# A change to a kernel

A Trainium2 kernel in raw Bass. Each change is traced through the code before it is run; then its result is given, and at the end why.

## The inputs

From the reference program:

~~~python
D_MODEL = 1024
BATCH = 1
SEQ = 256
DEPTH = 2
N_MEM = 256
EPS = 1e-6
NEG_INF = -1e30
Q_BLOCK = 128
DIFF_HEADS = 8
DIFF_QK_DIM = 64
DIFF_V_DIM = 2 * DIFF_QK_DIM
DIFF_QK_WIDTH = 2 * DIFF_HEADS * DIFF_QK_DIM
DIFF_WIDTH = DIFF_HEADS * DIFF_V_DIM
DIL_GROUPS = ((128, 1), (512, 4), (2048, 16))
N_DIL_GROUPS = len(DIL_GROUPS)
DIL_HEADS = 4
DIL_HEAD_DIM = 128
DIL_WIDTH = DIL_HEADS * DIL_HEAD_DIM
DIL_QKV_WIDTH = N_DIL_GROUPS * DIL_WIDTH
MEM_HEADS = 4
MEM_HEAD_DIM = 128
MEM_WIDTH = MEM_HEADS * MEM_HEAD_DIM
N_BRANCH = 3
REL_BUCKETS = 32
REL_MAX_DIST = 1024
N_BIAS_HEADS = DIFF_HEADS + N_DIL_GROUPS * DIL_HEADS
IN_SIZES = (DIFF_QK_WIDTH, DIFF_QK_WIDTH, DIFF_WIDTH, DIFF_WIDTH,
            DIL_QKV_WIDTH, DIL_QKV_WIDTH, DIL_QKV_WIDTH, DIL_WIDTH,
            MEM_WIDTH, MEM_WIDTH, N_BRANCH * D_MODEL)
N_IN = sum(IN_SIZES)
DEPTH_2 = 4
N_MIXERS = 3
HEAD_DIM = 64
RMS_EPS = 1e-6
SWA_Q_HEADS = D_MODEL // HEAD_DIM
SWA_KV_HEADS = SWA_Q_HEADS // 4
def setup_inputs(seed=0):
    out = dict(first_inputs(seed))
    for name, value in second_inputs(seed + 1).items():
        if name != "x":
            out[name + "_2"] = value
    return out
def setup_inputs(seed=0):
    import zlib
    import numpy as np
    out = dict(_drawn_inputs(seed))
    spreads = {}
    factors = {'g_norm': 3.313,
     'g_mem': 8.0,
     'swa_sinks_2': 8.0,
     'gla_b_gate_2': 5.036,
     'gla_head_norm_2': 5.271}
    for name, (base, spread) in spreads.items():
        noise = np.random.default_rng([zlib.crc32(name.encode()), seed]).standard_normal(out[name].shape)
        drawn = base * np.exp(spread * noise) if base else spread * noise
        out[name] = __import__('jax').numpy.asarray(drawn.astype(out[name].dtype))
    for name, factor in factors.items():
        out[name] = (out[name] * factor).astype(out[name].dtype)
    return out
~~~

## The kernel

This version passes the check below. Parts that the changes do not touch are left out, as marked.

~~~python
import math
from contextlib import ExitStack
import numpy as np
import concourse.bass as bass
from concourse import mybir
F32 = mybir.dt.float32
F32R = mybir.dt.float32r
ALU = mybir.AluOpType
ACT = mybir.ActivationFunctionType
AXX = mybir.AxisListType.X
P = 128
D = 1024
# ... lines 13 to 21 left out
LOOK = 4
# ... lines 23 to 34 left out
def constants():
# ... lines 36 to 39 left out
    oh = (bucket(rel)[None, :] == np.arange(32)[:, None]).astype(np.float32)
# ... lines 41 to 136 left out
        self.ps, self.S, self.W = ps, S, W
# ... lines 138 to 141 left out
        self.ps, self.S, self.W = s.ps[:, k, :], s.S[:, 520 * k:520 * k + 514], s.W[:, 768 * k:768 * k + 512]
        self.ps_free, self.S_free, self.W_free = s.ps_free, s.S_free, s.W_free
class TA:
    def __init__(self, hi, lo):
        self.hi, self.lo = hi, lo
        self.tok = [[[], []] for _ in range(8)]
        self.tok_hi = [[[], []] for _ in range(8)]
        self.free = [[] for _ in range(8)]
    def write(self, b0, nb, toks, ts=(0, 1), hi=None):
# ... lines 151 to 156 left out
    def waits(self, b0, nb):
        return [t for b in range(b0, b0 + nb) for t in self.free[b]]
class Sub:
    def __init__(self, A, b0):
        self.A, self.b0 = A, b0
# ... lines 162 to 164 left out
    def waits(self, b, n):
        return self.A.waits(self.b0 + b, n)
# ... lines 167 to 183 left out
class Memory:
    def __init__(self, nc, ctx, I, C, out):
        def sb(name, shape, dt=F32):
            return ctx.enter_context(nc.sbuf_tensor(name, shape, dt))
        self.I, self.C, self.out = I, C, out
# ... lines 189 to 191 left out
        self.X = sb("X", [P, 2, D])
# ... lines 193 to 206 left out
        self.rmem = sb("rmem", [P, 2])
# ... lines 208 to 210 left out
        self.S = [sb(f"S{j}", [P, 1040]) for j in range(2)]
# ... lines 212 to 216 left out
        self.scratch = nc.dram_tensor("bias_scratch", (20, P, 512), F32, kind="Internal").ap()
def cseg(w, r0, nk, segs):
    res, at = [], 0
# ... lines 220 to 225 left out
def layer1_pieces(I, l):
# ... lines 227 to 230 left out
    def mkv(l):
        for u in range(2):
            add(("mkv", l, u), I["w_mem_kv"][l], D, [(u * 512, 512)])
    if l == 0:
        mkv(0)
        mkv(1)
# ... lines 237 to 298 left out
def spread(main, extra, skip, end):
# ... lines 300 to 303 left out
    for i, m in enumerate(main):
# ... lines 305 to 321 left out
class Order:
    def __init__(self, M, tally, eng):
        self.M, self.e, self.at, self.up = M, Engine(eng), tally.at, tally.up
        self.HT, self.OT = TA(M.HTh, M.HTl), TA(M.OTh, M.OTl)
        self.slots = [Slot(M.AB[j], M.S[j], M.W[j]) for j in range(2)]
        for j, sl in enumerate(self.slots):
            sl.j = j
        self.gfree, self.gheld, self.gage = [[] for _ in range(4)], [False] * 4, [0] * 4
        self.pfree, self.pbusy = [[] for _ in range(NB)], [False] * NB
        self.smn, self.nid = 0, 0
        self.pend, self.live, self.place, self.age = [], [None] * 2, list(self.slots), 0
        self.stream = weight_stream(M.I)
        self.piece, self.half, self.halves, self.adaq, self.held, self.steps = 0, 0, [], [], 0, 0
# ... lines 335 to 341 stand in the diff
        self.later, self.rests, self.early, self.soon, self.seats = [], [], None, [], False
        self.seat, self.clk, self.loose = None, {"PE": 0, "DVE": 0, "ACT": 0}, []
        self.afree, self.aheld, self.bclk = [[] for _ in range(4)], [False] * 4, [0] * 8
    def h_none(self, *a):
        pass
    h_load = h_memset = h_piece = h_split = h_rest = h_ada = h_ada_sum = h_mm = h_mm1 = h_none
    h_copy = h_silu = h_tanh = h_gate = h_square = h_rstd = h_mean = h_pow = h_rows = h_none
    h_tr = h_affine = h_split_tr = h_cols = h_lam = h_btab = h_bias = h_addx = h_resid = h_none
    h_mod_T = h_xa = h_gu0 = h_gu0_tr = h_amod = h_narrow = h_rope = h_kvT = h_none
    h_gu = h_down = h_down1 = h_end = h_none
    h_diff = h_mem = h_dil = h_four = h_bring = h_w16 = h_sel = h_foxz = h_gla = h_mask = h_identr = h_fin = h_glaz = h_none
    def new(self, sem):
        self.nid += 1
        return sem, self.nid
    def gbank(self):
        if self.seats:
            g = min((self.bclk[g], self.gage[g], g) for g in range(4) if not self.gheld[g])[2]
            self.gage[g], self.bclk[g] = max(self.gage) + 1, max(self.bclk[g], self.clk["PE"]) + 0.7
            return g
        g = min((self.gage[g], g) for g in range(4) if not self.gheld[g])[1]
        self.gage[g] = max(self.gage) + 1
        return g
    def smc(self, n):
        if self.smn % SM + n > SM:
            self.smn += SM - self.smn % SM
        a = self.smn % SM
        self.smn += n
        return self.M.sm[:, a:a + n]
    def blk(self, n):
        return Blk(self, n)
    def mk_blk(self, n):
        def fits():
            return any(not any(self.pbusy[k:k + n]) for k in range(NB - n + 1)) and (
                self.pbusy.count(False) >= n + 2 or not self.busy())
        if self.seats and self.busy() and not fits():
            self.advance(lambda: fits() or not self.busy())
        return Blk(self, n)
    def busy(self):
        return bool(self.pend) or bool(self.loose) or any(x is not None for x in self.live)
    def spend(self, engine, us, ready=0):
# ... lines 382 to 385 left out
    def bank_free(self, b):
        return self.gfree[b] if b < 4 else self.afree[b - 4]
# ... lines 388 to 392 left out
    def hand_back(self, b, free, at):
        self.bclk[b] = at
        if b < 4:
            self.gfree[b], self.gheld[b] = free, False
# ... lines 397 to 407 left out
    def advance(self, done=None):
        while done is None or not done():
# ... lines 410 to 416 left out
            for u in [u for u in self.live if u is not None] + self.loose:
                engine, what, kc, us, after = u["ops"][u.s]
                if what in ("pv", "y") and not u["there"](what) or what == "tr" and u.kind == "bring" and not u["there"]():
                    continue
                at, bank = max(u["ends"][u.s if after < 0 else after] + (self.slack if engine == "PE" else 0.1), self.clk[engine]), None
# ... lines 422 to 449 left out
            {"four": self.four, "bring": self.bring, "gla": self.gla, "fin": self.fin, "mem": self.mem, "dil": self.dil,
# ... lines 451 to 520 left out
        self.soon = [x for x in self.soon if x[0] > 0]
# ... lines 522 to 525 left out
    def fetch(self):
# ... lines 527 to 541 left out
        elif kind == "w":
# ... lines 543 to 546 left out
            if self.early:
                self.early -= 1
# ... lines 549 to 561 left out
        done = ("ve_ada", p.ada)
# ... lines 563 to 575 left out
    def urgent(self):
        for k, (_, n, _) in enumerate(self.halves):
# ... lines 578 to 595 left out
    def rest(self):
        for p in self.rests:
            self.rest1(p)
        self.rests = []
    def refill(self, n=LOOK + 1):
        while len(self.halves) < n and self.held + len(self.halves) < NSPL and self.piece < len(self.stream):
            self.fetch()
    def take(self, key, ahead=True):
        if ahead:
            self.refill()
        elif not self.halves:
            self.refill(1)
# ... lines 608 to 614 left out
    def give(self, n, used):
        self.held -= 1
        self.spl_free[n % NSPL] = [used]
    def ada_sums(self, age=6):
        while self.adaq and self.steps - self.adaq[0][4] >= age and not all(self.gheld):
            l, u, b, acc, _ = self.adaq.pop(0)
            g = self.gbank()
            summed, m = ("pe_ada", (l, u)), ("ve_mod", (l, u))
            self.h_ada_sum(g, b, acc, self.gfree[g], summed, l, u, m)
            b.release([summed])
            self.gfree[g] = [m]
            if u == 11:
                self.h_amod(l, m, ("ve_mod", (l, "a")))
                self.modq.append(l)
    def mod_rows(self):
        l = self.modq.pop(0)
        g, b = self.gbank(), self.mk_blk(1)
        tr, have = self.new("pe_tr"), self.new("ac_tr")
        self.h_mod_T(g, b, l, self.gfree[g], ("ve_mod", (l, "a")), tr, have)
        self.gfree[g] = [have]
        self.mod_ev[l] = self.load("POOL", f"mod{l}", self.M.mrows[l], b.a[0:64, 0:P], [have])
        b.release([self.mod_ev[l]])
    def mod_row(self, l, c):
        while l not in self.mod_ev:
            if not self.modq:
                self.ada_sums(0)
            self.mod_rows()
        b, src = self.mk_blk(4), self.M.mrows[l, c:c + 8, :].rearrange("c p -> (c p)")
        b.tok = [self.load("POOL", f"mr{l}_{c}", b.a, src.unsqueeze(0).to_broadcast([P, D]), b.w + [self.mod_ev[l]])]
        return b
    def modulated(self, l, jn):
        return Norm(self, self.mod_row(l, 48 + 8 * jn), self.mod_row(l, 24 * jn))
    def gemm(self, A, b0, key, K, modes, evac):
        if self.seats:
            self.advance(lambda: self.gheld.count(False) > 2)
        gs, nk = [], K // P
        for _ in range(2):
            gs.append(self.gbank())
            self.gheld[gs[-1]] = True
        for kk in range(0, nk, 2):
            end = kk == nk - 2
            n, lo = self.take(key)
# ... lines 657 to 662 stand in the diff
            if kk == 2 and self.deferred:
                self.deferred.pop()()
            if kk % 4 == 2:
                if end:
                    for b in range(b0, b0 + nk):
                        A.free[b] = [used]
                    for g in range(modes == "TT", 2):
                        self.evacuate(gs[g], evac, g, used)
                self.ada_sums()
            if kk == 4 and self.modq:
                self.mod_rows()
            self.tick()
        return used
    def evacuate(self, b, evac, g, full):
        self.gfree[b], self.gheld[b], self.gage[b] = evac(g, self.M.GB[b], full), False, max(self.gage) + 1
        self.bclk[b] = max(self.clk["PE"] + 0.7, self.clk["ACT"])
    def ev_copy(self, blk):
        def f(g, ps, full):
            done = self.new("ac_ev")
            self.spend("ACT", 0.62, self.clk["PE"])
            self.h_copy(blk.a[:, g * 512:g * 512 + 512], ps[:, :], full, blk.w, done)
            blk.tok = blk.tok + [done]
            return [done]
        return f
# ... lines 687 to 691 left out
        done = self.new("ve_ev")
        self.spend("DVE", 0.7, self.spend("ACT", 0.62, self.clk["PE"]))
        self.h_silu(blk.a[:, g * 512:g * 512 + 512], ps[:, :], full, blk.w, self.new("ac_ev"), done)
        blk.tok = blk.tok + [done]
        return [done]
    def load(self, queue, name, dst, src, waits=()):
        ev = (name, "in")
        self.h_load(queue, ev, dst, src, waits)
        return ev
    def mean(self, t, N):
        q, done = self.smc(1), self.new("ve_n")
        self.h_mean(q, N.n4[:, 2 * t:2 * t + 1], N.n4[:, 2 * t + 1:2 * t + 2], N.sq[t], done)
        return q, done
    def rstd(self, q, have, r=None):
        r = self.smc(1) if r is None else r
        done = self.new("po_r")
        self.h_pow(q, r, have, done)
        return r, done
    def square(self, N, t, u, src, ready, tmp):
        done = self.new("ac_sq")
        self.h_square(tmp, src, ready, N.n4[:, 2 * t + u:2 * t + u + 1], done)
        N.sq[t].append(done)
        tmp.release([done])
    def times_gain(self, N, t, u, src, ready):
        if N.row[t] is None:
            N.row[t] = self.mk_blk(4)
        c, done = slice(u * 512, u * 512 + 512), self.new("ve_n")
        self.h_xa(N.row[t].a[:, c], src, N.A.a[:, c], ready, N.A.tok + N.row[t].w, done)
        N.row[t].tok = N.row[t].tok + [done]
    def row_gain(self, name, src, queue="POOL"):
        b = self.mk_blk(4)
        b.tok = [self.load(queue, name, b.a, src.unsqueeze(0).to_broadcast([P, D]), b.w)]
        return b
    def rstd_of(self, ss, n, mult, ready):
        ms, r = self.smc(n), self.smc(n)
        mean, done = self.new("ve_n"), self.new("po_r")
        self.h_rstd(ss, ms, r, n, mult, ready, mean, done)
        return r, done
    def tr4(self, src, ready):
        g, tr = self.gbank(), self.new("pe_tr")
        self.h_tr(g, src, ready, self.gfree[g], tr)
        return g, tr
    def affine(self, t, c, g, tr, scol, bcol, ctok, hn=False):
        tmp, have = self.mk_blk(2), self.new("ac_tr" if c else "ve_tr")
        self.h_affine(g, tmp, c, hn, scol, bcol, tr, ctok, have)
        self.gfree[g] = [have]
        return tmp, have
    def split_tr(self, t, c, g, dst, tmp, have, const=1.0):
        hi, lo = self.new("ac_tr"), self.new("ve_tr")
        src = (self.M.GB[g][:, :] if tmp is None else tmp.a).rearrange("p (k q) -> p k q", k=4)
        self.h_split_tr(dst.hi[:, 4 * c:4 * c + 4, t * P:t * P + P], dst.lo[:, 4 * c:4 * c + 4, t * P:t * P + P],
                        src, const if tmp is None else None, have, dst.waits(4 * c, 4), hi, lo)
        if tmp is None:
            self.gfree[g] = [lo]
        else:
            tmp.release([lo])
        dst.write(4 * c, 4, [lo], (t,), [hi])
    def to_T(self, src, ready, dst, scol=None, bcol=None, const=1.0, ctok=(), nk=8, hn=False):
        for t in range(2):
            for c in range(nk // 4):
# ... lines 752 to 755 left out
                self.split_tr(t, c, g, dst, tmp, have, const)
        return [tr]
    def turn(self, last, make, head):
        head.ahead = False
        self.early = 2
# ... lines 761 to 772 left out
        self.rest()
        self.early = None
# ... lines 775 to 779 left out
        for i in range(n):
            self.refill()
            head(1, i)
    def normed(self, N):
        def make(t):
            self.xtok[t] = N.nx[t] + N.sq[t]
            q, have = self.mean(t, N)
            self.rest()
            self.refill(4 + t)
# ... lines 789 to 791 left out
            row, done = N.row[t], [self.new("ve_n"), self.new("ve_n")]
            for c in range(2):
                w = slice(c * 512, c * 512 + 512)
                if N.B is None:
                    self.h_rows(row.a[:, w], self.M.X[:, t, w], r, N.A.a[:, w], ALU.mult, [tr] + N.nx[t] + N.A.tok + row.w,
                                done[c])
                else:
                    self.h_rows(row.a[:, w], row.a[:, w], r, N.B.a[:, w], ALU.add, [tr] + row.tok + N.B.tok, done[c])
# ... lines 800 to 803 left out
            def part(c):
# ... lines 805 to 807 left out
                return lambda: self.split_tr(t, c, g, self.HT, None, tr)
            return part
        return make
    def apart(self, A, key, evac):
        return Apart(self, A, key, evac)
# ... lines 813 to 820 stand in the diff
        zero = self.new("ve_set")
        self.h_memset(vr, 0.0, zero)
        rows = ((0, 64, I["norm_gain_2"].rearrange("l j (a p) -> (l j a) p", p=P)),
                (64, 72, I["c_2"].rearrange("l (a p) -> (l a) p", p=P)),
                (72, 74, I["gla_head_norm_2"].rearrange("l (a p) -> (l a) p", p=P)))
        for r0, r1, src in rows:
            tvr = ("vr", r0)
            self.h_load("SP", tvr, vr[r0:r1, :], src, [zero])
# ... lines 829 to 838 stand in the diff
        ohb = self.mk_blk(4)
        rbb = self.mk_blk(3)
        oh, dmk, rbt = ohb.a[0:32, 0:512], ohb.a[0:20, 512:1024], rbb.a[0:32, 0:20]
        toh = self.load("POOL", "oh", oh, C["onehot"])
        tdm = self.load("POOL", "dm", dmk, C["dilmask"])
        trb = self.load("POOL", "rb", rbt, I["rel_bias"])
        self.tconst = self.new("ve_set")
        self.h_memset(M.ones[:, :], 1.0, self.new("ve_set"))
        self.h_memset(M.mhalf[:, :], -0.5, self.tconst)
        self.tid, self.tidr = tid, self.new("ac_set")
        self.h_identr(tid, self.tidr)
# ... lines 850 to 884 stand in the diff
        if n and "bias" not in u.kw:
            if len(self.bias_at) < n:
                return False
            self.get_bias(u)
        return True
    def no_bias(self, u, free):
        for r, _ in u["bias"]:
            self.bias_free[r] = free
# ... lines 893 to 903 left out
    def diff(self, u, what, kc, b):
# ... lines 905 to 908 left out
        elif what == "max":
            u["nm"], u["su"], u["rc"], u["r1"] = self.smc(4), self.smc(4), self.smc(4), self.smc(2)
            u["ss"], u["rs2"] = self.smc(2), self.smc(2)
# ... lines 912 to 934 left out
    def mem(self, u, what, kc, b):
        sl, B, h = u["sl"], u["B"], u["h"]
        self.grasp(u, what, kc, b)
        if what == "max":
            u["nm"], u["su"], u["nm2"], u["rc"] = (self.smc(2) for _ in range(4))
# ... lines 940 to 961 left out
    def dil(self, u, what, kc, b):
        sl, B, h = u["sl"], u["B"], u["h"]
        self.grasp(u, what, kc, b)
        if what == "max":
            u["nm"], u["su"], u["rc"] = self.smc(1), self.smc(1), self.smc(1)
# ... lines 967 to 1016 left out
    def fin(self, u, what, kc, b):
        end = u["ends"][-1]
        if what == "pv":
            u["b"]["pv", 0] = b
            self.hold(b)
            u["ss"], u["rs2"] = self.smc(2), self.smc(2)
# ... lines 1023 to 1028 left out
        elif what == "y":
            self.hand_back(u["b"]["pv", 0], [u.ev("ve", "y")], end)
            out = u["out"]
            out["ready"].append(u.ev("ve", "y"))
            if len(out["ready"]) == 2:
                ops = [("PE", "tr", 0, 0.5, 0), ("ACT", "hi", 0, 0.9, 1), ("DVE", "lo", 0, 0.9, 2)]
                for t in range(2):
# ... lines 1036 to 1063 stand in the diff
                self.split_tr(t, c, g, self.OT, None, tr)
                if t and c:
                    memb.release([tr])
            return f
        self.soon += [[1 + 2 * t + c, mem1(t, c)] for t in range(2) for c in range(2)]
        self.mkvb[0]["v"] = self.mk_blk(4)
        self.gemm(self.HT, 0, ("mkv", 0, 1), D, "TT", self.ev_copy(self.mkvb[0]["v"]))
        make = self.normed(N)
        part = [make(0), make(1)]
        self.soon += [[1 + 2 * t + c, lambda t=t, c=c: part[t](c)()] for t in range(2) for c in range(2)]
        B = [self.mk_blk(4), self.mk_blk(4)]
        self.gemm(self.OT, 0, ("mkv", 1, 0), D, "FF", self.ev_copy(B[0]))
        self.gemm(self.OT, 0, ("mkv", 1, 1), D, "TT", self.ev_copy(B[1]))
        return B
    def layer1_head(self, l):
        b4 = self.mk_blk(4)
        return b4, self.apart(self.HT, ("dil", l, 0, 3), self.ev_copy(b4))
    def layer1(self, l):
        M, I = self.M, self.M.I
        HT, OT, gemm = self.HT, self.OT, self.gemm
        if l == 0:
            self.xtok = [[self.tx], [self.tx]]
# ... lines 1086 to 1090 left out
            self.parked = [self.load("POOL", f"kv{i}", M.kvs[i], b.a, b.tok) for i, b in enumerate(kv1)]
            for i, b in enumerate(kv1):
                b.release([self.parked[i]])
        else:
            b4 = self.b4
            self.mkvb = [{"k": self.mk_blk(4), "v": self.mk_blk(4)}]
            for i, b in enumerate(self.mkvb[0].values()):
                b.tok = [self.load("POOL", f"kvb{i}", b.a, M.kvs[i], b.w + [self.parked[i]])]
        B = self.mkvb[0]
# ... lines 1100 to 1107 stand in the diff
        ops = [("PE", "lg", 0, 0.95, -1), ("DVE", "max", 0, 0.9, -1), ("ACT", "exp", 0, 1.0, -1), ("DVE", "w", 0, 0.9, -1),
               ("PE", "tr", 0, 0.5, -1), ("ACT", "cp", 0, 0.62, -1), ("PE", "pv", 0, 0.9, -1), ("DVE", "o", 0, 0.45, -1)] + tail
        for h in range(4):
            self.pend.append(self.queue("mem", ("mem", l, h), ops, self.clk["PE"] + 0.7, h=h, B=B, st=st,
                                        there=lambda what: True))
        sts = [st]
        for pr in range(2):
            b1 = self.mk_blk(4)
            gemm(HT, 0, ("dil", l, pr, 0), D, "FF", self.ev_copy(b1))
            b2 = self.mk_blk(4)
            gemm(HT, 0, ("dil", l, pr, 1), D, "FF", self.ev_copy(b2))
            b3 = self.mk_blk(4)
            gemm(HT, 0, ("dil", l, pr, 2), D, "FF", self.ev_copy(b3))
            if pr:
                b4 = self.mk_blk(4)
                gemm(HT, 0, ("dil", l, pr, 3), D, "TT", self.ev_copy(b4))
            b5 = self.mk_blk(4)
            copy5, silu5 = self.ev_copy(b5), self.ev_silu(b5)
            gemm(HT, 0, ("dil", l, pr, 4), D, "TF",
# ... lines 1127 to 1144 left out
        for hf in range(2):
            vb = self.mk_blk(4)
            gemm(HT, 0, ("diff", l, hf, 2), D, "TT", self.ev_copy(vb))
            gb = self.mk_blk(4)
            gemm(HT, 0, ("diff", l, hf, 3), D, "TT", self.ev_silu(gb))
            kb = self.mk_blk(4)
            gemm(HT, 0, ("diff", l, hf, 1), D, "FF", self.ev_copy(kb))
            qb = self.mk_blk(4)
            gemm(HT, 0, ("diff", l, hf, 0), D, "FF", self.ev_copy(qb))
# ... lines 1154 to 1163 left out
        def gate_of(i, u):
# ... lines 1165 to 1171 left out
            gemm(HT, 0, ("gate", l, i, u), D, "TT", ev)
            return gb
        def y_of(key, b0, K, u, gb, first):
# ... lines 1175 to 1190 left out
            gemm(OT, b0, key, K, "TT", ev)
# ... lines 1192 to 1204 left out
        N = Norm(self, self.row_gain("gn1", I["g_norm"][1]) if l == 0 else None)
        def resid(u):
            return lambda t, ps, full: self.residual(None, u, t, ps[:, :], full, N, l == 0 and u * t == 1)
        def merge(t):
            self.refill(4 + t)
            self.rest()
            def part(c):
# ... lines 1212 to 1214 left out
                return lambda: self.split_tr(t, c, g, HT, None, tr, 0.5)
            return part
        self.turn(ya.both(), merge, self.apart(HT, ("wo", l, 0), resid(0)))
# ... lines 1218 to 1242 left out
    def residual(self, gb, u, t, ps, full, N, late=False):
# ... lines 1244 to 1262 left out
        M, j = self.M, l // 3
# ... lines 1264 to 1347 left out
        src = wb.a[:, 0:P].rearrange("p (c n) -> p c n", n=16)
# ... lines 1349 to 1363 left out
        M, V, R, st = self.M, [self.glaV, None], [None, None], {"n": [0, 0]}
# ... lines 1365 to 1375 left out
        self.gfree[g] = [("ve_gla", 0)]
# ... lines 1377 to 1437 left out
        M, vb, st = self.M, [self.foxv, None], {"t": [], "n": [0, 0]}
# ... lines 1439 to 1445 left out
        self.gfree[g] = [("ve_fox", 0)]
# ... lines 1447 to 1460 left out
        done = []
# ... lines 1462 to 1495 left out
    def out_proj(self, l, end):
# ... lines 1497 to 1517 left out
        N = self.modulated(l, 1)
# ... lines 1519 to 1543 left out
    def ffn_head(self, l):
# ... lines 1545 to 1553 left out
        return self.apart(self.HT, ("gu", l, 0), ev)
    def ffn(self, l):
        M, OT = self.M, self.OT
        acc_free = self.slots[0].ps_free + self.slots[1].ps_free
        act, made = self.ffn0
        def act_T():
            g, tr = self.gbank(), self.new("pe_tr")
            self.h_gu0_tr(g, act, made, self.gfree[g], tr)
# ... lines 1562 to 1565 left out
            self.gfree[g] = [lo]
            OT.write(0, 2, [lo])
        self.deferred.append(act_T)
        def down(v):
            b0 = 2 * (v % 4)
            for kc in range(2):
                n, lo = self.take(("dn", l, v))
                used = ("pe_w", n)
                self.h_down(b0 + kc, n % NSPL, lo, acc_free if v == 0 and kc == 0 else [], v == 0 and kc == 0, used)
                self.give(n, used)
                OT.free[b0 + kc] = [used]
        for v in range(1, 11):
            b0 = 2 * (v % 4)
            tmp = self.mk_blk(4)
            keep = {}
            def ev(g, ps, full):
# ... lines 1582 to 1586 left out
                self.h_gu(1, ps[:, :], full, tmp, None, keep["g"], u, (b0, OT.waits(b0, 2)), hi, lo, v == 10)
                OT.write(b0, 2, [lo])
                keep["r"] = [lo]
                return [u]
            self.gemm(self.HT, 0, ("gu", l, v), D, "FF", ev)
# ... lines 1592 to 1594 left out
            if v == 7 and l in (0, 1):
                w = M.I[("gla_w_in_2", "fox_w_in_2")[l]][0][:, 3072:3088]
                self.narrow_load(w, ("w16a", "w16b")[l])
                if l == 1:
                    self.selb = self.mk_blk(1)
                    self.tsel = self.load("POOL", "sel", self.selb.a[:, 0:16], M.C["foxsel"], self.selb.w)
# ... lines 1601 to 1605 left out
            if v == 8:
                N = self.modulated(l + 1, 0) if l < 3 else Norm(self, self.row_gain("fn", M.I["final_norm_2"]))
# ... lines 1608 to 1639 left out
        stored = []
        for t in range(2):
            for f in last[0] if t == 0 else last[1] + last[2]:
                f()
            for u, d in enumerate(self.final_norm(t, N, N.A, lambda u: yb.a[:, t * D + u * 512:t * D + u * 512 + 512])):
                stored.append(self.load("SP", f"out{t}{u}", M.out[0][t * P:t * P + P, u * 512:u * 512 + 512],
                                        yb.a[:, t * D + u * 512:t * D + u * 512 + 512], [d]))
        return stored
    def run(self):
        M = self.M
        self.setup()
        for l in range(2):
            self.layer1(l)
        for l in range(4):
            end = (self.swa_layer, self.gla_layer, self.fox_layer)[l % 3](l)
# ... lines 1655 to 1661 stand in the diff
    def both(self):
        return [[lambda t=t, i=i: self(t, i) for i in ks] for t, ks in ((0, range(4)), (1, range(3)), (1, (3,)))]
    def __call__(self, t, i):
        o = self.o
        if t == 0:
            self.ns.append(o.take(self.key, self.ahead))
        if i == 0:
            if o.seats:
                o.advance(lambda: o.gheld.count(False) > 1)
            self.g = o.gbank()
            o.gheld[self.g] = True
        n, lo = self.ns[i]
        done = (("pe_first", "pe_w")[t], n)
        o.h_mm1(self.A, 2 * i, n % NSPL, lo, t, self.g, i == 0, i == 3, o.gfree[self.g], done)
        o.spend("PE", 1.36)
        if t:
# ... lines 1678 to 1680 left out
            if o.seats:
                o.refill()
# ... lines 1683 to 1685 left out
class Blk:
# ... lines 1687 to 1695 left out
        self.tok = []
    def release(self, toks):
        for j in range(self.k, self.k + self.n):
            self.o.pbusy[j] = False
            self.o.pfree[j] = list(toks)
class Norm:
    def __init__(self, o, A, B=None):
        self.n4, self.A, self.B, self.nx, self.sq, self.row = o.smc(4), A, B, [[], []], [[], []], [None, None]
class Seat:
    def __init__(self, o):
        a = o.M.bias_t[:, :, :].rearrange("p r c -> p (r c)")
        self.S, self.W = a[:, 0:1024], a[:, 1024:2304]
        self.S_free = self.W_free = [x for r in o.bias_free for x in r]
class TensorE(Order):
# ... lines 1710 to 1713 left out
    def h_mm(self, A, kb, s, lo, modes, gs, start, end, free, used, first):
        e, M = self.e, self.M
# ... lines 1716 to 1719 left out
        if modes == "TT":
# ... lines 1721 to 1732 left out
            mm.then_inc(*self.up(used))
# ... lines 1734 to 1751 left out
        mm.then_inc(*self.up(used))
    def h_mm1(self, A, kb, s, lo, t, g, start, end, free, done):
        e, M = self.e, self.M
# ... lines 1755 to 1769 left out
        e, M = self.e, self.M
# ... lines 1771 to 1778 left out
        e, M = self.e, self.M
# ... lines 1780 to 1785 left out
        e, M = self.e, self.M
# ... lines 1787 to 1793 left out
    def h_cols(self, g, g2, vr, ab, ready, trs, tcols, tadb, th, tanh, tc8):
        e, M = self.e, self.M
        for t in ready:
            e.wait_ge(*self.at(t))
        e.transpose(M.GB[g][:, 0:P], vr, M.ident[:, :])
        for i in range(2):
            mm = e.transpose(M.GB[g2][:, 96 * i:96 * i + 96], ab[i].a[0:96, 0:P], M.ident[0:96, 0:96])
        mm.then_inc(*self.up(trs))
    def h_btab(self, g, rbt, oh, dmk, btb, ready, tdm, mm, done):
        e, M = self.e, self.M
        for t in ready:
            e.wait_ge(*self.at(t))
        e.matmul(M.GB[g][0:20, :], rbt, oh, True, True).then_inc(*self.up(mm))
    def h_mod_T(self, g, b, l, free, ready, tr, have):
        e, M = self.e, self.M
# ... lines 1809 to 1812 left out
        e, M = self.e, self.M
# ... lines 1814 to 1821 left out
        e, M = self.e, self.M
# ... lines 1823 to 1828 left out
    def h_narrow(self, g, lo, free, full):
        e, M, HT = self.e, self.M, self.HT
# ... lines 1831 to 1840 left out
        e, M = self.e, self.M
# ... lines 1842 to 1857 left out
        e, M = self.e, self.M
# ... lines 1859 to 1863 left out
    def h_down(self, b, s, lo, free, start, used):
        e, M, OT = self.e, self.M, self.OT
# ... lines 1866 to 1872 left out
        mm.then_inc(*self.up(used))
    def h_down1(self, t, ns, b, s, lo, end, done):
        e, M, OT = self.e, self.M, self.OT
# ... lines 1876 to 1883 left out
        e, M, sl, j = self.e, self.M, u["sl"], u["h"] % 4
# ... lines 1885 to 1916 left out
        e, M, sl, h, B = self.e, self.M, u["sl"], u["h"], u["B"]
# ... lines 1918 to 1944 left out
        e, M, sl, hh, B = self.e, self.M, u["sl"], u["h"], u["B"]
# ... lines 1946 to 1974 left out
    def h_four(self, u, what, kc):
        e, M, sl, t = self.e, self.M, u["sl"], u["t"]
        K = (t + 1) * P
# ... lines 1978 to 2021 left out
            mm = e.transpose(self.bank_ps(b)[:, k * P:k * P + P], u["src"][:, k * P:k * P + P], self.M.ident[:, :])
        mm.then_inc(*self.up(u.ev("pe", "tr")))
    def h_gla(self, u, what):
        e, M, sl, h, t = self.e, self.M, u["sl"], u["h"], u["t"]
# ... lines 2026 to 2062 left out
class ScalarE(Order):
# ... lines 2064 to 2093 left out
    def h_cols(self, g, g2, vr, ab, ready, trs, tcols, tadb, th, tanh, tc8):
        e = self.e
        e.wait_ge(*self.at(tcols))
        e.activation(th, self.M.cols[:, COL["c"]:COL["c"] + 8], ACT.Tanh, scale=0.5).then_inc(*self.up(tanh))
    def h_lam(self, lamb, rbb, lm, tlam, summed, expd, done):
        e = self.e
        e.wait_ge(*self.at(summed))
        e.activation(lm, lm, ACT.Exp).then_inc(*self.up(expd))
# ... lines 2102 to 2117 left out
        e.activation(hi_ap, src, ACT.Copy, scale=1.0 if const is None else const).then_inc(*self.up(hi))
# ... lines 2119 to 2152 left out
        e, M = self.e, self.M
# ... lines 2154 to 2168 left out
    def h_gu(self, part, ps, full, tmp, tanh, gated, u, dst, hi, lo, end):
# ... lines 2170 to 2176 left out
        b0, free = dst
# ... lines 2178 to 2238 left out
    def h_identr(self, tid, done):
        self.e.wait_ge(*self.at(tid))
# ... lines 2241 to 2245 left out
    def h_four(self, u, what, kc):
        e, M, sl, t = self.e, self.M, u["sl"], u["t"]
        K = (t + 1) * P
# ... lines 2249 to 2263 left out
    def h_bring(self, u, what):
# ... lines 2265 to 2267 left out
        src = self.bank_ps(u["b"]["tr", 0]).rearrange("p (n c) -> p n c", n=4)
# ... lines 2269 to 2273 left out
        else:
# ... lines 2275 to 2280 left out
            e.wait_ge(*self.at(self.tcols))
# ... lines 2282 to 2307 left out
class VectorE(Order):
# ... lines 2309 to 2313 left out
        e, M = self.e, self.M
        e.wait_ge(*self.at(hi))
        e.tensor_tensor(M.wlo[:, s], src, M.whi[:, s].bitcast(F32), ALU.subtract).then_inc(*self.up(lo))
    def h_ada(self, rw, k, acc, ld, done):
        e, c8 = self.e, self.M.c8
        e.wait_ge(*self.at(ld))
        e.wait_ge(*self.at(self.tc8))
# ... lines 2321 to 2332 left out
    def h_ada_sum(self, g, b, acc, free, summed, l, u, done):
        e, M = self.e, self.M
        e.wait_ge(*self.at(summed))
        e.wait_ge(*self.at(self.tadb))
# ... lines 2337 to 2363 left out
    def h_rows(self, out, src, r, other, op, waits, done):
        e = self.e
        for t in waits:
            e.wait_ge(*self.at(t))
        e.scalar_tensor_tensor(out, src, r, other, ALU.mult, op).then_inc(*self.up(done))
# ... lines 2369 to 2372 left out
    def h_cols(self, g, g2, vr, ab, ready, trs, tcols, tadb, th, tanh, tc8):
        e, M = self.e, self.M
        ccol = M.cols[:, COL["c"]:COL["c"] + 8]
        e.wait_ge(*self.at(trs))
        e.tensor_copy(M.cols[:, :], M.GB[g][:, 0:80]).then_inc(*self.up(tcols))
        e.tensor_copy(M.adb[:, :], M.GB[g2][:, 0:192]).then_inc(*self.up(tadb))
        e.wait_ge(*self.at(tanh))
        e.scalar_tensor_tensor(th, th, 1.0, ccol, ALU.add, ALU.mult).then_inc(*self.up(("ve_set", "th")))
        e.wait_ge(*self.at(("ve_set", "th")))
        e.tensor_scalar(M.c8[:, :], th, 0.5, None, ALU.mult).then_inc(*self.up(tc8))
    def h_lam(self, lamb, rbb, lm, tlam, summed, expd, done):
        e, nlam = self.e, self.M.nlam
        lprod = lamb.a.rearrange("p (l a b) -> p l a b", l=2, a=4)
        pr = rbb.a[:, 64:320].rearrange("p (l c b) -> p l c b", l=2, c=2)
        lm2 = lm.rearrange("p (l c) -> p l c", c=2)
        e.wait_ge(*self.at(tlam))
        e.tensor_tensor(pr, lprod[:, :, 0::2, :], lprod[:, :, 1::2, :], ALU.mult).then_inc(*self.up(("ve_set", "l0")))
        e.wait_ge(*self.at(("ve_set", "l0")))
        e.tensor_reduce(lm, pr.rearrange("p l c b -> p (l c) b"), ALU.add).then_inc(*self.up(summed))
        e.wait_ge(*self.at(expd))
        e.tensor_tensor(nlam[:, :], lm2[:, :, 1], lm2[:, :, 0], ALU.subtract).then_inc(*self.up(("ve_set", "l1")))
        e.wait_ge(*self.at(("ve_set", "l1")))
        for l in range(2):
            op = e.tensor_scalar(nlam[:, l:l + 1], nlam[:, l:l + 1], -LAM_INIT[l], None, ALU.add)
        op.then_inc(*self.up(done))
    def h_btab(self, g, rbt, oh, dmk, btb, ready, tdm, mm, done):
        e, M = self.e, self.M
        e.wait_ge(*self.at(mm))
        e.wait_ge(*self.at(tdm))
        for t in btb.w:
            e.wait_ge(*self.at(t))
        e.tensor_tensor(btb.a[0:20, :], M.GB[g][0:20, :], dmk, ALU.add).then_inc(*self.up(done))
# ... lines 2405 to 2407 left out
        e, M = self.e, self.M
# ... lines 2409 to 2441 left out
    def h_amod(self, l, summed, done):
        e, M = self.e, self.M
        e.wait_ge(*self.at(summed))
        e.wait_ge(*self.at(self.tcols))
# ... lines 2446 to 2465 left out
        e, M = self.e, self.M
# ... lines 2467 to 2474 left out
        e, M, la, tmp = self.e, self.M, F["la"], F["tmp"]
# ... lines 2476 to 2496 left out
        e, M = self.e, self.M
# ... lines 2498 to 2537 left out
    def h_gu(self, part, ps, full, tmp, tanh, gated, u, dst, hi, lo, end):
# ... lines 2539 to 2549 left out
        if end:
            b0 = dst[0]
# ... lines 2552 to 2556 left out
        e, M, sl, l, j = self.e, self.M, u["sl"], u["l"], u["h"] % 4
        S = sl.S[:, 0:1024].rearrange("p (m t k) -> p m t k", t=2, m=2)
# ... lines 2559 to 2630 left out
        e, M, sl, hh, B = self.e, self.M, u["sl"], u["h"], u["B"]
# ... lines 2632 to 2658 left out
    def h_four(self, u, what, kc):
        e, M, sl, t = self.e, self.M, u["sl"], u["t"]
        K = (t + 1) * P
# ... lines 2662 to 2688 left out
    def h_bring(self, u, what):
# ... lines 2690 to 2692 left out
        src = self.bank_ps(u["b"]["tr", 0]).rearrange("p (n c) -> p n c", n=4)
        ot = slice(4 * u["u"], 4 * u["u"] + 4), slice(t * P, t * P + P)
# ... lines 2695 to 2704 left out
    def h_gla(self, u, what):
# ... lines 2706 to 2709 left out
        if what == "k":
            for x in [u.ev("ac", "e")] + u["k"].tok + sl.W_free + u["first"]:
                e.wait_ge(*self.at(x))
            op = e.tensor_tensor(KE[:, 0:7, :], S8[:, 0:7, :], k.unsqueeze(1).to_broadcast([P, 7, P]), ALU.mult)
# ... lines 2714 to 2716 left out
        elif what == "q":
# ... lines 2718 to 2720 left out
            e.tensor_tensor(S8[:, 0:n, :], S8[:, 0:n, :], q.unsqueeze(1).to_broadcast([P, n, P]),
# ... lines 2722 to 2747 left out
class GpSimdE(Order):
    def h_load(self, queue, ev, dst, src, waits):
        if queue != "POOL":
# ... lines 2751 to 2753 left out
        self.e.dma_start(dst, src).then_inc(*self.up(ev, 16))
# ... lines 2755 to 2771 left out
    def h_bias(self, r, src, scr, free, ev):
        e = self.e
        e.wait_ge(*self.at(scr))
        for t in free:
            e.wait_ge(*self.at(t))
        e.dma_start(self.M.bias_t[:, r, :], src).then_inc(*self.up(ev, 16))
    def h_rope(self, ps, t, dst, nh, tmp, cb, full, trp, free, read, done):
        e = self.e
        e.wait_ge(*self.at(read))
        e.tensor_tensor(dst, dst, tmp.a[:, 0:nh * 64], ALU.add).then_inc(*self.up(done))
    def h_gu(self, part, ps, full, tmp, tanh, gated, u, dst, hi, lo, end):
# ... lines 2783 to 2785 left out
        b0, free = dst
        e.wait_ge(*self.at(hi))
        e.tensor_tensor(OT.lo[:, b0:b0 + 2, :].rearrange("p a c -> p (a c)"), tmp.a[:, 512:1024],
                        OT.hi[:, b0:b0 + 2, :].rearrange("p a c -> p (a c)").bitcast(F32),
                        ALU.subtract).then_inc(*self.up(lo))
class SyncE(Order):
    def h_load(self, queue, ev, dst, src, waits):
        if queue != "SP":
# ... lines 2794 to 2796 left out
        self.e.dma_start(dst, src).then_inc(*self.up(ev, 16))
    def h_piece(self, r, segs, i, free):
        for t in free:
            self.e.wait_ge(*self.at(t))
        for n, (at, width, src) in enumerate(segs):
# ... lines 2802 to 2808 stand in the diff
        M = Memory(nc, ctx, I, C, out)
        tally = Tally(nc, ctx)
        tally.begin(False)
        for engine in (TensorE, ScalarE, VectorE, GpSimdE, SyncE):
            engine(M, tally, None).run()
# ... lines 2814 to 2820 left out
_INS = ['x', 'mem', 'g_norm', 'w_in', 'diff_lambda', 'w_mem_kv', 'g_mem', 'w_br_diff', 'w_br_dil', 'w_br_mem',
# ... lines 2822 to 2844 left out
~~~

## The check

Each version is built for the chip and then run in the instruction-level simulator with its race detector on. The run must end, and the outputs must be finite and agree with the reference within bounds. A version can fail by a data race, a semaphore race, a deadlock, NaN or inf, wrong values, a read of memory that it has not written, or a refusal by the build. The simulator fills memory that was never written with NaN and refuses most reads of bytes that still belong to an earlier tile.

## Change 1, to the kernel above

~~~diff
--- before.py
+++ after.py
@@ -335,7 +335,7 @@
         self.raw_free, self.todo, self.freed, self.landed = [[] for _ in range(NRAW)], [], [-9] * NRAW, -9
         self.spl_free = [[] for _ in range(NSPL)]
         self.acc = None
-        self.modq, self.mod_ev, self.deferred, self.scr = [], {}, [], []
+        self.modq, self.mod_ev, self.deferred, self.scr, self.step = [], {}, [], {}, None
         self.bias_free, self.bias_at = [[] for _ in range(6)], list(range(6))
         self.w16_free = []
         self.mkvb = []
@@ -657,6 +657,7 @@
             used, first = ("pe_w", n), ("pe_first", n)
             self.h_mm(A, b0 + kk, n % NSPL, lo, modes, gs, kk == 0, end, [self.gfree[g] for g in gs], used, first)
             self.give(n, used)
+            self.step = used
             self.spend("PE", 2.75)
             if end and modes == "TT":
                 self.evacuate(gs[0], evac, 0, first)
@@ -813,8 +814,8 @@
     def setup(self):
         M, I, C = self.M, self.M.I, self.M.C
         self.memb = memb = self.mk_blk(8)
-        self.tmem = self.load("SP", "mem0", memb.a.rearrange("p (t d) -> p t d", t=2),
-                              I["mem"][0].rearrange("(t p) d -> p t d", p=P))
+        self.tmem = [self.load("SP", f"mem{t}", memb.a[:, t * D:t * D + D], I["mem"][0][t * P:t * P + P, :]) for t in range(2)]
+        self.gm = [self.row_gain("gm0", I["g_mem"][0], "SP"), None]
         vrows = self.mk_blk(1)
         vr = vrows.a[:, 0:P]
         tid = self.load("SP", "id", M.ident[:, :], C["ident"])
@@ -829,10 +830,6 @@
         ab = [self.mk_blk(1), self.mk_blk(1)]
         abv = I["ada_b_2"].rearrange("l (a p) -> (l a) p", p=P)
         tab = [self.load("SP", f"ab{i}", ab[i].a[0:96, 0:P], abv[96 * i:96 * i + 96, :]) for i in range(2)]
-        self.tx = self.load("SP", "x", M.X[:, :, :], I["x"][0].rearrange("(t p) d -> p t d", p=P))
-        self.gm = [self.row_gain("gm0", I["g_mem"][0], "SP"), None]
-        self.gn = self.row_gain("gn0", I["g_norm"][0], "SP")
-        self.gm[1] = self.row_gain("gm1", I["g_mem"][1])
         lamb = self.mk_blk(2)
         tlam = self.load("POOL", "lam", lamb.a,
                          I["diff_lambda"].rearrange("l a b -> (l a b)").unsqueeze(0).to_broadcast([P, 512]))
@@ -850,35 +847,46 @@
         N = Norm(self, None)
         for t in range(2):
             for u in range(2):
-                self.square(N, t, u, memb.a[:, t * D + u * 512:t * D + u * 512 + 512], self.tmem, self.mk_blk(2))
+                self.square(N, t, u, memb.a[:, t * D + u * 512:t * D + u * 512 + 512], self.tmem[t], self.mk_blk(2))
         self.trmem = [self.rstd(*self.mean(t, N), r=M.rmem[:, t:t + 1])[1] for t in range(2)]
-        g, g2 = self.gbank(), self.gbank()
-        trs, self.tcols, self.tadb, self.tc8 = self.new("pe_tr"), self.new("ve_set"), self.new("ve_set"), self.new("ve_set")
-        self.h_cols(g, g2, vr, ab, [tid, tvr] + tab, trs, self.tcols, self.tadb, self.smc(8), self.new("ac_set"), self.tc8)
-        self.gfree[g], self.gfree[g2] = [self.tcols], [self.tadb]
-        vrows.release([trs])
-        for b in ab:
-            b.release([trs])
-        self.tnlam = self.new("ve_set")
-        self.h_lam(lamb, rbb, self.smc(4), tlam, self.new("ve_set"), self.new("ac_set"), self.tnlam)
-        lamb.release([self.tnlam])
-        g = self.gbank()
-        self.btb = self.mk_blk(2)
-        mm, self.tbt = self.new("pe_tr"), self.new("ve_set")
-        self.h_btab(g, rbt, oh, dmk, self.btb, [toh, trb], tdm, mm, self.tbt)
-        self.gfree[g] = [self.tbt]
-        for b in (ohb, rbb):
-            b.release([self.tbt, mm, self.tnlam])
-    def write_scratch(self, after):
-        self.scr.append(self.load("POOL", "scr", self.M.scratch,
-                                  self.btb.a[0:20, :].unsqueeze(1).to_broadcast([20, P, 512]), [self.tbt, after]))
+        self.early = 0
+        self.refill(2)
+        self.tx = self.load("SP", "x", M.X[:, :, :], I["x"][0].rearrange("(t p) d -> p t d", p=P))
+        self.gm[1] = self.row_gain("gm1", I["g_mem"][1], "SP")
+        self.gn = self.row_gain("gn0", I["g_norm"][0], "SP")
+        def columns():
+            g, g2 = self.gbank(), self.gbank()
+            trs, self.tcols, self.tadb, self.tc8 = self.new("pe_tr"), self.new("ve_set"), self.new("ve_set"), self.new("ve_set")
+            self.h_cols(g, g2, vr, ab, [tid, tvr] + tab + self.gfree[g] + self.gfree[g2], trs, self.tcols, self.tadb, self.smc(8), self.new("ac_set"), self.tc8)
+            self.gfree[g], self.gfree[g2] = [self.tcols], [self.tadb]
+            vrows.release([trs])
+            for b in ab:
+                b.release([trs])
+        def table():
+            self.tnlam = self.new("ve_set")
+            self.h_lam(lamb, rbb, self.smc(4), tlam, self.new("ve_set"), self.new("ac_set"), self.tnlam)
+            lamb.release([self.tnlam])
+            g = self.gbank()
+            self.btb = self.mk_blk(2)
+            mm, self.tbt = self.new("pe_tr"), self.new("ve_set")
+            self.h_btab(g, rbt, oh, dmk, self.btb, [toh, trb] + self.gfree[g], tdm, mm, self.tbt)
+            self.gfree[g] = [self.tbt]
+            for b in (ohb, rbb):
+                b.release([self.tbt, mm, self.tnlam])
+        self.small = [columns, table]
+    def write_scratch(self, k):
+        h = (8, 12, 16, 0, 4)[k]
+        self.scr[h // 4] = self.load("POOL", f"scr{k}", self.M.scratch[h:h + 4],
+                                     self.btb.a[h:h + 4, :].unsqueeze(1).to_broadcast([4, P, 512]), [self.tbt, self.step])
+        if k == 4:
+            self.btb.release(list(self.scr.values()))
     def get_bias(self, u):
         u["bias"] = []
         for i, h in enumerate([u["h"]] if u.kind == "diff" else [8 + gi * 4 + u["h"] for gi in range(3)]):
             r = self.bias_at.pop(0)
             src = bass.AP(self.M.scratch.tensor, h * P * 512 + 127, [[511, P], [1, 384]])
             ev = (f"bias{r}", (u.name, i))
-            self.h_bias(r, src, self.scr[0], self.bias_free[r], ev)
+            self.h_bias(r, src, self.scr[h // 4], self.bias_free[r], ev)
             u["bias"].append((r, ev))
     def biased(self, u):
         n = {"diff": 1, "dil": 3}.get(u.kind, 0)
@@ -1036,28 +1044,33 @@
                     self.loose.append(self.queue("bring", u.name + ("o", t), ops, end, next=None, ready=out["ready"],
                                                  src=out["R"].a[:, t * 512:t * 512 + 512], t=t, u=out["u"], st=out["st"], blk=None,
                                                  scol=self.M.cols[:, COL["head"]:COL["head"] + 2]))
-    def mem_rows(self, src, dst, gm, ready):
-        done = [[self.new("ve_n"), self.new("ve_n")] for t in range(2)]
-        for t in range(2):
-            for c in range(2):
-                w = slice(t * D + c * 512, t * D + c * 512 + 512)
-                self.h_rows(dst[:, w], src[:, w], self.M.rmem[:, t:t + 1], gm.a[:, c * 512:c * 512 + 512], ALU.mult,
-                            [self.trmem[t]] + ready + gm.tok, done[t][c])
-        gm.release([done[1][1]])
+    def mem_rows(self, t, src, dst, gm, ready):
+        done = [self.new("ve_n"), self.new("ve_n")]
+        for c in range(2):
+            w = slice(t * D + c * 512, t * D + c * 512 + 512)
+            self.h_rows(dst[:, w], src[:, w], self.M.rmem[:, t:t + 1], gm.a[:, c * 512:c * 512 + 512], ALU.mult,
+                        [self.trmem[t]] + ready + gm.tok, done[c])
+        if t:
+            gm.release([done[1]])
         return done
     def mem_kv(self):
         memb, b0 = self.memb, self.mk_blk(8)
-        d0 = self.mem_rows(memb.a, b0.a, self.gm[0], [self.tmem] + b0.w)
+        d0 = [self.mem_rows(t, memb.a, b0.a, self.gm[0], [self.tmem[t]] + b0.w) for t in range(2)]
         b0.release(self.to_T(lambda t: b0.a[:, t * D:t * D + D], [[[x] for x in d] for d in d0], self.HT))
-        d1 = self.mem_rows(memb.a, memb.a, self.gm[1], [d0[1][1]])
-        N = Norm(self, self.gn)
-        for t in range(2):
+        self.rest()
+        self.early = None
+        N, d1 = Norm(self, self.gn), [None, None]
+        def rows1(t):
+            d1[t] = self.mem_rows(t, memb.a, memb.a, self.gm[1], [d0[t][1]])
+        def squares(t):
             for u in range(2):
                 self.square(N, t, u, self.M.X[:, t, u * 512:u * 512 + 512], self.tx, self.mk_blk(2))
             N.nx[t].append(self.tx)
+        self.soon += [[1, self.small[0]], [2, self.small[1]], [2, lambda: rows1(0)], [3, lambda: rows1(1)],
+                      [3, lambda: squares(0)], [4, lambda: squares(1)]]
+        self.soon += [[at, lambda k=k: self.write_scratch(k)] for k, at in enumerate((4, 8, 12, 24, 32))]
         self.mkvb = [{"k": self.mk_blk(4)}]
-        used = self.gemm(self.HT, 0, ("mkv", 0, 0), D, "FF", self.ev_copy(self.mkvb[0]["k"]))
-        self.write_scratch(used)
+        self.gemm(self.HT, 0, ("mkv", 0, 0), D, "FF", self.ev_copy(self.mkvb[0]["k"]))
         def mem1(t, c):
             def f():
                 g, tr = self.tr4(memb.a[:, t * D + c * 512:t * D + c * 512 + 512], [d1[t][c]])
@@ -1100,8 +1113,6 @@
         self.sit((4, 6), 1, False, 0.7)
         B["q"], B["g"], B["lg"] = self.mk_blk(4), self.mk_blk(4), 0
         gemm(HT, 0, ("mq", l), D, "FF", self.ev_copy(B["q"]))
-        if l == 0:
-            self.btb.release(self.scr)
         gemm(HT, 0, ("mg", l), D, "FF", self.ev_silu(B["g"]))
         st = {"n": 0}
         tail = [("ACT", "hi", 0, 0.4, -1), ("DVE", "lo", 0, 0.45, -1)]
@@ -1655,7 +1666,7 @@
             self.out_proj(l, end)
             stored = self.ffn(l)
         assert self.piece == len(self.stream) and not self.halves
-        self.h_end(stored, self.scr[0])
+        self.h_end(stored, list(self.scr.values()))
 class Apart:
     def __init__(self, o, A, key, evac):
         self.o, self.A, self.key, self.evac, self.steps, self.ns, self.g, self.ahead = o, A, key, evac, 4, [], None, True
@@ -2802,7 +2813,7 @@
             dst = self.M.raw[:, r].rearrange("p c n -> p (c n)") if at == "dn" else self.M.raw[:, r, :, at:at + width]
             self.e.dma_start(dst, src).then_inc(*self.up((f"raw{r}", (i, n)), 16))
     def h_end(self, stored, scr):
-        for t in stored + [scr]:
+        for t in stored + scr:
             self.e.wait_ge(*self.at(t))
 def program(nc, I, C, out):
     with ExitStack() as ctx:
~~~

### Trace

1. The diff in order.
- `self.scr` becomes a dict, and `self.step = None` is added.
- `gemm` records `self.step = used`, a `pe_w` event.
- The memory load is split into `mem0` and `mem1`. `gm0` moves forward on SP.
- The loads of x, `gn0` and `gm1` move behind the squares and `refill(2)`, and `gm1` changes from POOL to SP.
- `h_cols`, `h_lam` and `h_btab` move into closures `columns` and `table`, with `self.gfree[...]` added to their waits.
- `write_scratch(k)` writes four heads per DMA. `get_bias` waits on `self.scr[h // 4]`.
- `mem_rows` works per t. `mem_kv` puts the moved work into `self.soon`.
- The release of `btb` moves to k == 4. `h_end` waits on a list.

2. Split memory load. Piece t is `memb.a[:, t*D:t*D+D]` from rows t*128 to t*128+127, the same bytes as the former rearranged load. Square (t,u) reads columns t*1024+u*512 and waits on `self.tmem[t]`. The first `mem_rows` also waits on `self.tmem[t]`. Each reader waits for its own half.

3. Identity matrix. Formerly TensorE's first instruction was `h_cols`, whose ready list held `tid`. Now the transposes of `b0` in `to_T` precede it. `tid` is a local name that setup also keeps as `self.tid`, and the signature of `h_tr`, whose wait list is left out, does not carry it. Can TensorE read `M.ident` before its DMA has landed? SP issues `mem0, mem1, gm0, id`, but the Trainium skill's DMA page says issue order does not order completion, so queue position gives nothing.
Follow the semaphores instead. `self.h_identr(tid, self.tidr)` in setup precedes the square loop, and ScalarE runs `self.e.wait_ge(*self.at(tid))` there. ScalarE's stream reaches the squares only after that wait. `N.sq[t]` feeds `mean`, then `rstd` on the Pool engine, which gives `self.trmem[t]`. `h_rows` waits on `self.trmem[t]`, and each transpose waits on `d0`. The chain id, ScalarE wait, `ac_sq`, `ve_n`, `po_r`, `ve_n`, TensorE is complete for both t.

4. Other waits that went with the block. `tcols`, `tadb` and `tc8` are waited on explicitly in `h_amod`, `h_ada_sum` and `h_ada`. `h_pow` precedes the moved block in both versions, so it loses nothing from the move.

5. Names before use. `h_ada` reads `self.tc8`, now created only when `columns` runs at count 1. An ada piece handled on VectorE before that would meet a missing attribute. `refill(2)` in setup runs with `self.early = 0`, then `self.rest()` runs, and the first `take` fetches up to LOOK + 1 = 5 halves. The stream begins with `mkv(0)` and `mkv(1)`. Where the first ada piece falls is set by `skip` in `spread`, and that is left out, as are the fetch lines. The printed lines neither show nor exclude an ada piece that early. This stays open.

6. `soon` by hand. A K = 1024 gemm has kk = 0, 2, 4, 6, so four ticks. Gemm `mkv 0 0`: tick 1 `columns`; tick 2 `table` then `rows1(0)`; tick 3 `rows1(1)`, `squares(0)`; tick 4 `squares(1)`, `write_scratch(0)`. `btb` and `tbt` exist from tick 2. `self.step` is set before each tick, so it is not None. The `mem1` entries are added after this gemm, when `d1` is filled. `make(0)`, `make(1)` follow the second gemm, when `N.sq` and `N.nx` are filled.

7. PSUM banks in the closures. The gemm holds two of four banks, and `gbank` excludes held ones. The first call raises `gage`, so the second returns the other free bank. These banks were last used by `to_T`, whose `gfree` is `[lo]`. The new `+ self.gfree[g] + self.gfree[g2]` makes TensorE wait for those reads, and `table` adds its own `self.gfree[g]`. After `columns`, the entries become `[tcols]` and `[tadb]`, the VectorE copies that read the banks. ScalarE's tanh reads SBUF `cols`, not PSUM.

8. In-place `rows1`. It overwrites `memb` after waiting `d0[t][1]`. VectorE issues c = 0 before c = 1, and the event of c = 1 follows it on the same in-order engine. ScalarE's squares of `memb` are covered by `trmem[t]`. TensorE read `b0`, not `memb`. `gm[1]` is released only at t = 1 with the last read.

9. Scratch. k = 0..4 gives h = 8, 12, 16, 0, 4 and keys 2, 3, 4, 0, 1, together 20 disjoint heads. A bias read starts at h*65536+127 and ends at 127 + 127*511 + 383 = 65407 inside the head, below 65536, so the one key `h // 4` suffices. The source is four partitions with a zero step in dim 1 and 512 contiguous elements; the partition stays dim 0. A DMA source may repeat.

10. Is each key present in time? Dil heads need keys 2, 3, 4, made at counts 4, 8, 12. The four `mkv` gemms already take 16 ticks. Diff heads need keys 0 and 1, at 24 and 32. Before any diff unit come 16 ticks of `mkv`, 8 of `mq` and `mg`, at least 16 of the first dil pair, then more. Count 32 is passed first. `btb` is released with all five DMA events.

11. Can POOL block on `self.step`? The event belongs to a TensorE step created earlier in the common order, and all waits name earlier events. The same would hold for SP if it waited on `ac_sq` for a reused block. No cycle forms.

12. Blocks. When `b0` is taken, the live ones are memb 8, gm0 4, vrows 1, ab 2, lamb 2, ohb 4, rbb 3, gm1 4, gn 4, which makes 32, plus 8 = 40. Formerly the peak was 32 + a 2-block temporary = 34. `NB` is left out, so the fit, including 8 contiguous blocks, cannot be settled. Later phases take k, v, q, g and five 4-block tiles, 36 if all were held at once, so a pool of this order is plausible.

13. End. `h_end(stored, list(self.scr.values()))` meets `stored + scr`, list plus list. Five `scr{k}` names each carry one DMA, so no increments mix. The number of semaphores grows by five.

14. Weighing. No fault is established. The riskiest new access is TensorE's read of `M.ident` ahead of `h_cols`, closed by ScalarE's wait in `h_identr` before the squares. What stays open is the block pool size and the position of the first ada piece, both build-time matters. The forecast is that the version passes.

Verdict before the run: it passes the check (chance of passing: 73 in 100).

### Result

The version passed the check. It also gave the right result on a Trainium2 chip.

## Why change 1 passed

A near version failed with a data race:

~~~text
PsumBankConflict: PSUM bank conflict (core 0): PE WRITE(G2) and the earlier DVE READ(G2) both use PSUM bank 2, partitions 0-31, and nothing orders them: the earlier instruction is DVE instruction #19 and engine PE is only synchronized with DVE instructions through #15.
Prior Instruction I-17619 : DVE TensorCopy wait:S[s_pe_tr]>=5 out=[dt.float32@cols_set:[[80, 128], [1, 80]]] in=[dt.float32@G2_set:[[512, 128], [1, 80]]]  update:S[s_ve_set]++1
[cut]
~~~

From that version to this one:

~~~diff
--- before.py
+++ after.py
@@ -858,5 +858,5 @@
             g, g2 = self.gbank(), self.gbank()
             trs, self.tcols, self.tadb, self.tc8 = self.new("pe_tr"), self.new("ve_set"), self.new("ve_set"), self.new("ve_set")
-            self.h_cols(g, g2, vr, ab, [tid, tvr] + tab, trs, self.tcols, self.tadb, self.smc(8), self.new("ac_set"), self.tc8)
+            self.h_cols(g, g2, vr, ab, [tid, tvr] + tab + self.gfree[g] + self.gfree[g2], trs, self.tcols, self.tadb, self.smc(8), self.new("ac_set"), self.tc8)
             self.gfree[g], self.gfree[g2] = [self.tcols], [self.tadb]
             vrows.release([trs])
@@ -870,5 +870,5 @@
             self.btb = self.mk_blk(2)
             mm, self.tbt = self.new("pe_tr"), self.new("ve_set")
-            self.h_btab(g, rbt, oh, dmk, self.btb, [toh, trb], tdm, mm, self.tbt)
+            self.h_btab(g, rbt, oh, dmk, self.btb, [toh, trb] + self.gfree[g], tdm, mm, self.tbt)
             self.gfree[g] = [self.tbt]
             for b in (ohb, rbb):
~~~

The risky place is `table()`, which runs one tick after `columns()`, inside the gemm `("mkv", 0, 0)`. `to_T` rotates through all four banks, and the gemm then holds two. `columns` takes the other two, and VectorE's `e.tensor_copy(M.cols[:, :], M.GB[g][:, 0:80])` reads the first. `table` calls `gbank()` and gets that bank back as the older of the two.

The near version's message names the DVE read exactly: the copy from G2 into cols, waiting on `s_pe_tr` at 5, that is four `to_T` transposes plus `h_cols`. It gives no id for the PE write. The likely one is `e.matmul(M.GB[g][0:20, :], rbt, oh, True, True)`, whose 20 rows lie in partitions 0-31. Its ready list `[toh, trb]` held no VectorE event.

Here `[toh, trb] + self.gfree[g]` carries `[self.tcols]`, so PE waits for the copy. The additions in `columns` put the free events of its two banks in the ready list in the same way, though the near version's message reports no fault there. Formerly both calls ran in setup, before `to_T`, on three different fresh banks.

The rule is in the message and on the PSUM page: accesses by two engines to one bank and quadrant need an order.

The trace in hindsight. The forecast was right. Step 7 decided it: it named the added `gfree` terms and the entries `[tcols]` and `[tadb]`, though it did not say that `table` gets back the first bank of `columns`. The pass settles the doubts of steps 5 and 12: no ada piece needed `tc8` too early, and the blocks fitted. Step 6 rested on the largely left-out tick code, step 12 on the unprinted `NB`, and step 13 on the unprinted `Tally`.

To carry over. When one-time setup work is moved into the middle of a stream that rotates PSUM banks, check that each moved TensorE write waits on the bank's current free events, including those left by the moved block just before it.
